# A change to a kernel

A Trainium2 kernel in Tile. Each change is traced through the code before it is run; then its result is given, and at the end why.

## The inputs

From the reference program:

~~~python
D_MODEL = 1024
BATCH = 1
SEQ = 1024
DEPTH = 1
EPS = 1e-6
N_MOD = 6
CONV_WIDTH = D_MODEL
CONV_KERNEL = 31
MLSTM_HEADS = 4
MLSTM_HEAD_DIM = D_MODEL // MLSTM_HEADS
MLSTM_WIDTH = MLSTM_HEADS * MLSTM_HEAD_DIM
QK_CONV = 4
CHUNK = 64
D_FF = ((8 * D_MODEL + 3 * 256 - 1) // (3 * 256)) * 256
N_GLU = 2 * CONV_WIDTH
N_QK = 2 * MLSTM_WIDTH
N_V = MLSTM_WIDTH
N_O = MLSTM_WIDTH
N_IF = 2 * MLSTM_HEADS
N_MERGE = 2 * D_MODEL
N_IN = N_GLU + N_QK + N_V + N_O + N_IF + N_MERGE
IN_SPLITS = (N_GLU, N_GLU + N_QK, N_GLU + N_QK + N_V, N_GLU + N_QK + N_V + N_O,
             N_GLU + N_QK + N_V + N_O + N_IF)
F_BIAS_OFFSET = N_GLU + N_QK + N_V + N_O + MLSTM_HEADS
kernel_name = "hybrid_conformer_mlstm_adaln_block"
~~~

The reference program's inputs, by name, type and shape:

~~~text
x: float32 [1, 1024, 1024]
c: float32 [1, 1024]
w_ada: float32 [1, 1024, 6144]
b_ada: float32 [1, 6144]
norm_mix_g: float32 [1, 1024]
w_in: float32 [1, 1024, 8200]
b_in: float32 [1, 8200]
conv_dw_w: float32 [1, 31, 1024]
conv_dw_b: float32 [1, 1024]
conv_ln_g: float32 [1, 1024]
conv_ln_b: float32 [1, 1024]
w_conv_pw: float32 [1, 1024, 1024]
b_conv_pw: float32 [1, 1024]
qk_conv_w: float32 [1, 4, 2048]
qk_conv_b: float32 [1, 2048]
mlstm_norm_g: float32 [1, 1024]
w_out: float32 [1, 1024, 1024]
norm_ffn_g: float32 [1, 1024]
w_ffn_up: float32 [1, 1024, 5632]
w_ffn_down: float32 [1, 2816, 1024]
final_norm_g: float32 [1024]
~~~

## The kernel

This version passes the check below. Parts that the changes do not touch are left out, as marked.

~~~python
from contextlib import ExitStack
import concourse.bass as bass
import concourse.tile as tile
from concourse import mybir
from concourse.masks import make_identity
from concourse._compat import with_exitstack
F32 = mybir.dt.float32
F32R = mybir.dt.float32r
I32 = mybir.dt.int32
AF = mybir.ActivationFunctionType
OP = mybir.AluOpType
AX = mybir.AxisListType
S = 1024
D = 1024
KT = 8
NH = 4
FF = 2816
FT = FF // 128
EPS = 1e-6
TAPS = 31
PUMP = 6500
SCALE = "vvvvvvva"
EVAC = ("aaaaaaaa", "avaavaav")
ON_POOL = (0, 1)
LATER = 500
EARLY = 0
PACE = 2
KU = 2
PL = "2a 2b 2c 2d 2e 2u 2s 2f"
AT = (6, 9, 12, 15, 33, 33)
KX = 6
MACC = 3
XB = 7
GLU_B = 1024
# ... lines 35 to 39 left out
def hybrid_block(ctx: ExitStack, tc: tile.TileContext, x, c, w_ada, b_ada, norm_mix_g, w_in, b_in,
                 conv_dw_w, conv_dw_b, conv_ln_g, conv_ln_b, w_conv_pw, b_conv_pw, qk_conv_w,
                 qk_conv_b, mlstm_norm_g, w_out, norm_ffn_g, w_ffn_up, w_ffn_down, final_norm_g, out):
    nc = tc.nc
    PSUM = bass.MemoryType.PSUM
    x2, out2 = x[0], out[0]
    wada, win, wpw, wo = w_ada[0], w_in[0], w_conv_pw[0], w_out[0]
    wup, wdn = w_ffn_up[0], w_ffn_down[0]
    const = ctx.enter_context(tc.tile_pool(name="const", bufs=1))
    big = ctx.enter_context(tc.tile_pool(name="big", bufs=8))
    wp = ctx.enter_context(tc.tile_pool(name="wp", bufs=2))
    dram = ctx.enter_context(tc.tile_pool(name="dram", bufs=1, space=bass.MemoryType.DRAM))
    ps = ctx.enter_context(tc.tile_pool(name="ps", bufs=2, space=PSUM))
    def ps_mm():
        return ps.tile([128, 2, 512], F32, name="mm", bufs=2)
    def ps_a():
        return ps.tile([128, 512], F32, name="pa", bufs=1)
    def ps_n():
        return ps.tile([128, 512], F32, name="pn", bufs=1)
    def ps_c():
        return ps.tile([128, 512], F32, name="pc", bufs=2)
    bg = []
    credit = [0.0]
    delay = [LATER]
    def pump(ns):
        credit[0] = min(credit[0] + ns, 1e9) if bg else 0.0
        while bg and credit[0] > 0:
            cost, fn = bg.pop(0)
            at = tc.cur_priority
            tc.cur_priority = at + delay[0]
            fn()
            tc.cur_priority = at
            credit[0] -= cost
    ident = const.tile([128, 128], F32, name="ident")
    make_identity(nc, ident)
    minus_half = const.tile([128, 8], F32, name="minus_half")
    nc.vector.memset(minus_half, -0.5)
    ones_col = const.tile([128, 1], F32, name="ones_col")
    nc.vector.memset(ones_col, 1.0)
    ones_d = const.tile([128, 128], F32, name="ones_d")
    nc.vector.memset(ones_d, 1.0 / D)
    ones_v = const.tile([64, 128], F32R, name="ones_v")
    nc.vector.memset(ones_v.bitcast(F32), 1.0)
    ones16 = ones_col[0:16, 0:1].to_broadcast([16, 256])
    def rsqrt(y, v):
        nc.gpsimd.tensor_tensor(y, v, minus_half[:, 0:v.shape[1]], op=OP.pow)
    def as_rows(ap, n):
        return bass.AP(tensor=ap.tensor, offset=ap.offset, ap=[[128, n], [1, 128]])
    cols = {}
    def param_rows(group, plan, t=None):
        if t is None:
            t = pro.tile([128, 128], F32, name=f"rows{group}")
        if sum(n for _, _, n in plan) < 128:
            nc.vector.memset(t, 0.0)
        at = 0
        for key, ap, n in plan:
            nc.sync.dma_start(t[at:at + n, :], ap)
            at += n
        return group, plan, t
    def param_columns(rows):
        group, plan, t = rows
        p = ps_a()
        nc.tensor.transpose(p[:, 0:128], t, ident)
        n = sum(n for _, _, n in plan)
        col = const.tile([128, n], F32, name=f"col{group}")
        nc.vector.tensor_copy(col, p[:, 0:n])
        at = 0
        for key, ap, n in plan:
            cols[key] = col[:, at:at + n]
            at += n
    def rows_at(ap, first, n):
        return bass.AP(tensor=ap.tensor, offset=ap.offset + first, ap=[[128, n], [1, 128]])
    def load_raw(src, row0, kt, col0):
        raw = wp.tile([128, kt, 128], F32, name="wraw", tag="wraw")
        nc.sync.dma_start(raw, src[row0:row0 + kt * 128, col0:col0 + 128].rearrange("(k p) e -> p k e", p=128))
        return raw
    def load_split(src, row0, kt, col0, hi=None, lo=None, raw=None, eng=None):
        if raw is None:
            raw = load_raw(src, row0, kt, col0)
        if hi is None:
            hi = wp.tile([128, kt, 128], F32R, name="whi", tag="whi")
            lo = wp.tile([128, kt, 128], F32R, name="wlo", tag="wlo")
        nc.scalar.activation(hi, raw, AF.Copy)
        (eng or nc.vector).tensor_sub(lo, raw, hi.bitcast(F32))
        return hi, lo
    HALVES = ((0, 512), (512, 1024))
    def mm_k(acc, k, kt, w, xh, xl, parts=HALVES):
        hi, lo = w
        for lhs, rhs, first, last in ((hi, xh, True, False), (hi, xl, False, False), (lo, xh, False, True)):
            for a, b in parts:
                nc.tensor.matmul(flat(acc)[:, a:b], lhs[:, k, :], rhs[k][:, a:b],
                                 start=(first and k == 0), stop=(last and k == kt - 1))
    def block(src, row0, kt, col0, xh, xl, w=None, busy=0):
        if w is None:
            w = load_split(src, row0, kt, col0)
        acc = ps_mm()
        for k in range(kt):
            mm_k(acc, k, kt, w, xh, xl)
        pump(busy)
        return acc
    def flat(t):
        return t.rearrange("p a b -> p (a b)")
    hh = [big.tile([128, S], F32R, name=f"hh{k}", tag="xa") for k in range(KT)]
    G1 = const.tile([128, KT], F32, name="G1")
    sh1 = const.tile([128, KT], F32, name="sh1")
    prologue = ExitStack()
    pro = prologue.enter_context(tc.tile_pool(name="pro", bufs=1, reuse_waits="tile"))
    rows = pro.tile([128, 8, 128], F32, name="rows", tag="macc", bufs=MACC)
    param_columns(param_rows(1, [("c", as_rows(c, 8), 8)], rows[:, 0]))
    sc_c = const.tile([128, KT], F32, name="sc_c")
    nc.scalar.activation(sc_c, cols["c"], AF.Silu)
    xt = []
    for i in range(4):
        t = pro.tile([128, 2, D], F32, name=f"xt{i}")
# ... lines 154 to 156 left out
    def load_ada(g):
        t = pro.tile([128, KT, 2, 256], F32, name="wad", tag="wad", bufs=4)
        for kh in range(2):
            for i in range(2):
                c0 = i * 1024 + g * 256
                nc.sync.dma_start(t[:, kh * 4:kh * 4 + 4, i, :],
                                  wada[kh * 512:(kh + 1) * 512, c0:c0 + 256].rearrange("(k p) e -> p k e", p=128))
        wad.append(t)
    param_columns(param_rows(6, [("b_ada", as_rows(b_ada, 48), 48), ("mix_g", as_rows(norm_mix_g, 8), 8)], rows[:, 1]))
    load_ada(0)
    WF = nc.gpsimd
    WN = nc.gpsimd
    w_first = []
    for i in range(2):
        w_hi, w_lo = (pro.tile([128, KT, 128], F32R, name=f"wf{i}{j}") for j in range(2))
# ... lines 172 to 176 left out
    def bcol(col0):
        if col0 < IF0:
            return cols["b_lo"][:, col0 // 128:col0 // 128 + 1]
        i = (col0 - MC0) // 128
        return cols["b_hi"][:, i:i + 1]
    def dw_col(j, ct):
        r = j * 8 + ct
        return cols["dw0"][:, r:r + 1] if r < 128 else cols["dw1"][:, r - 128:r - 127]
    rstd = pro.tile([128, 3, 8], F32, name="rstd")
    xT = [big.tile([128, S], F32, name=f"xT{k}", tag="xb") if k < XB else pro.tile([128, S], F32, name=f"xT{k}") for k in range(KT)]
# ... lines 187 to 209 left out
    mod_b = pro.tile([128, 4, 2, 2], F32, name="mod_b")
# ... lines 211 to 215 left out
    def mod_cols(g):
# ... lines 217 to 219 left out
        acc = pro.tile([128, 2, 2, 256], F32, name="macc", tag="macc", bufs=MACC)
# ... lines 221 to 233 left out
    def first_products(g):
        ks = (2 * g, 2 * g + 1)
        steps = [(i, k, n, x) for n, x in ((0, hh), (1, hh), (0, hl)) for k in ks for i in range(2)]
        if g == 3:
            steps.sort(key=lambda step: step[0])
        for i, k, n, x in steps:
            for a, b in HALVES:
                nc.tensor.matmul(flat(first[i])[:, a:b], w_first[i][n][:, k, :], x[k][:, a:b], start=(g == 0 and k == 0 and n == 0 and x is hh),
                                 stop=(g == 3 and k == KT - 1 and x is hl))
    hl = []
    for g in range(4):
        mod_cols(g)
        if g == 2:
            rows = pro.tile([128, 8, 128], F32, name="rows", tag="macc", bufs=MACC)
# ... lines 248 to 256 left out
            bif = const.tile([128, 8], F32, name="bif")
# ... lines 258 to 261 left out
        for k in ks:
            h = xT[k]
            hl.append(big.tile([128, S], F32R, name=f"hl{k}", tag="xb"))
# ... lines 265 to 269 left out
    for rows in later:
        param_columns(rows)
    prologue.close()
    cvp = ExitStack()
    cp = cvp.enter_context(tc.tile_pool(name="cp", bufs=2, side="right", reuse_waits="tile"))
    hap = ExitStack()
    ha = hap.enter_context(tc.tile_pool(name="ha", bufs=1, side="right", reuse_waits="tile"))
    hdp = ExitStack()
    hp = hdp.enter_context(tc.tile_pool(name="hp", bufs=1, side="left", reuse_waits="tile"))
    late = {}
    shift_id = hp.tile([128, 2, 256], F32R, name="shift_id")
# ... lines 281 to 283 left out
    def tmp4():
        return ha.tile([128, S], F32, name="t4", tag="t4", bufs=3)
    conv_d = [dram.tile([128, S], F32, name=f"conv_d{i}") for i in range(8)]
    mc_d = [dram.tile([128, S], F32, name=f"mc_d{i}") for i in range(8)]
    yg_d = [dram.tile([128, S], F32, name=f"yg_d{i}") for i in range(8)]
    def conv_tap(acc, a, j, ct):
        if j == 0:
            nc.scalar.activation(acc, a[:, 0:S], AF.Identity, scale=dw_col(0, ct), bias=cols["dw_b"][:, ct:ct + 1])
        else:
            nc.vector.scalar_tensor_tensor(acc, a[:, j:j + S], dw_col(j, ct), acc, op0=OP.mult, op1=OP.add)
    def glu_post(ct, pa, sg):
        a = cp.tile([128, TAPS - 1 + S], F32, name="a", tag="a", bufs=3)
# ... lines 296 to 298 left out
        def go(j):
            if j == 0:
                if "cv" in late:
                    box.append(late["cv"](ct))
                else:
                    box.append(cp.tile([128, S], F32, name="cacc", tag="cacc", bufs=2))
            conv_tap(box[0], a, j, ct)
            if j == TAPS - 1 and ct not in cv:
                nc.sync.dma_start(conv_d[ct], box[0])
                done.add(ct)
        for j in range(TAPS):
            bg.append((1200, lambda j=j: go(j)))
    def glu_gate(ct, pb):
        sg = tmp4()
        nc.scalar.activation(sg, flat(pb), AF.Sigmoid, bias=bcol(GLU_B + ct * 128))
        return sg
    cv = {}
    done = set()
    def wblock(col0, busy=PUMP, raw=None):
        w = load_split(win, 0, KT, col0, raw=raw, eng=WN if raw is not None else None)
        acc = ps_mm()
        for k in range(KT):
            mm_k(acc, k, KT, w, hh, hl)
            pump(busy / KT)
            yield
        return acc
    def run(steps):
        for _ in steps:
            pass
    def mix(main, filler, n):
        credit = 0.0
        while True:
            tc.cur_priority -= EARLY
            more = next(main, 1) is None
            tc.cur_priority += EARLY
            if not more:
                break
            credit += n
            while credit >= 1:
                next(filler, None)
                credit -= 1
    def glu(ct, raws=(None, None)):
        pb = yield from wblock(GLU_B + ct * 128, raw=raws[0])
        sg = glu_gate(ct, pb)
        pa = yield from wblock(ct * 128, raw=raws[1])
        glu_post(ct, pa, sg)
# ... lines 345 to 347 left out
    Mc, iw, wsc, en, gi, gf = (hp.tile(shape4, F32, name=n) for n in ("Mc", "iw", "wsc", "en", "gi", "gf"))
    ml, dec = (hp.tile([128, 4, 4], F32, name=n) for n in ("ml", "dec"))
    gq = hp.tile([128, 128], F32, name="gq")
# ... lines 351 to 354 left out
    def gates():
        wif_raw = hp.tile([128, KT, 8], F32, name="wif_raw")
        nc.sync.dma_start(wif_raw, win[:, IF0:IF0 + 8].rearrange("(k p) e -> p k e", p=128))
        wif = wp.tile([128, KT, 128], F32R, name="wif", tag="whi")
# ... lines 359 to 375 left out
        gsum = hp.tile([128, 8, 8], F32, name="gsum")
# ... lines 377 to 383 left out
        e1 = hp.tile([128, 32], F32, name="e1")
        z = hp.tile([128, 32], F32, name="z")
        z2 = hp.tile([128, 32], F32, name="z2")
        pl = hp.tile([128, 32], F32, name="pl")
# ... lines 388 to 407 left out
        bT = hp.tile([16, 256], F32, name="bT")
        uT = hp.tile([16, 256], F32, name="uT")
        cmT = hp.tile([16, 256], F32, name="cmT")
# ... lines 411 to 422 left out
        mst = hp.tile([128, 5, 4], F32, name="mst")
# ... lines 424 to 436 left out
    def qk_tile(col0, conv_i, scale, name):
        acc = yield from wblock(col0)
        raw = hp.tile([128, 3 + S], F32, name="qkraw", tag="qkraw")
        nc.gpsimd.memset(raw[:, 0:3], 0.0)
        nc.scalar.activation(raw[:, 3:], flat(acc), AF.Identity, bias=bcol(col0))
        cv = cp.tile([128, S], F32, name="cacc", tag="cacc", bufs=2)
# ... lines 443 to 446 left out
        nc.scalar.activation(cv, cv, AF.Silu, bias=cols["qk_b"][:, conv_i:conv_i + 1])
        hi = hp.tile([128, S], F32R, name=name + "h", tag=name + "h", bufs=2)
        lo = hp.tile([128, S], F32R, name=name + "l", tag=name + "l", bufs=2)
        nc.scalar.activation(hi, cv, AF.Copy, scale=scale)
# ... lines 451 to 455 left out
    def qkv(h):
        vh = hp.tile([128, 8, 258], F32R, name="vh")
        vl = hp.tile([128, 8, 258], F32R, name="vl")
# ... lines 459 to 462 left out
        b_raw, b_hi, b_two = (hp.tile([64, 256], dt, name=n) for n, dt in (("vb_raw", F32), ("vb_hi", F32R), ("vb_two", F32R)))
# ... lines 464 to 469 left out
        def v_weights():
            ws = []
            for kh in range(2):
                raw, hi, lo = (wp.tile([128, KT, 128], dt, name=n, tag=n).rearrange("p (k a) e -> p k (a e)", a=2)
                               for n, dt in (("wraw", F32), ("whi", F32R), ("wlo", F32R)))
                nc.sync.dma_start(raw, win[kh * 512:(kh + 1) * 512, bcols].rearrange("(k p) e -> p k e", p=128))
                nc.scalar.activation(hi, raw, AF.Copy)
                nc.vector.tensor_sub(lo, raw, hi.bitcast(F32))
                ws.append((hi, lo))
            return ws
# ... lines 480 to 505 left out
        return q, k, vh, vl
    def three(p, lh, ll, rh, rl, first, last):
        nc.tensor.matmul(p, lh, rh, start=first, stop=False)
        nc.tensor.matmul(p, lh, rl, start=False, stop=False)
        nc.tensor.matmul(p, ll, rh, start=False, stop=last)
    def decay_mask(h):
        dms = hp.tile([128, 4, 3, 128], F32, name="dms")
# ... lines 513 to 520 left out
        nc.scalar.activation(dms, dms, AF.Exp, scale=-1.0)
# ... lines 522 to 525 left out
    def mlstm(h, hm, q, k, vh, vl, dms):
        C = None
        for c in range(4):
# ... lines 529 to 539 left out
            sch = hp.tile([128, 3, 128], F32R, name="sch", tag="sch")
            scl = hp.tile([128, 3, 128], F32R, name="scl", tag="scl")
# ... lines 542 to 544 left out
            if c < 3:
                kwh = hp.tile([128, 2, 256], F32R, name="kwh", tag="kwh")
                kwl = hp.tile([128, 2, 256], F32R, name="kwl", tag="kwl")
# ... lines 548 to 558 left out
            if c % 2 == 0:
                num4 = hp.tile([128, 4, 258], F32, name="num4")
                st4 = hp.tile([128, 4, 6], F32, name="st4", tag="st4", bufs=2)
                mv4 = hp.tile([128, 4, 2], F32, name="mv4", tag="mv4", bufs=2)
# ... lines 563 to 582 left out
            if c < 3:
                Cn = hp.tile([128, 2, 258], F32, name="Cst", tag="Cst") if c == 0 else C[2]
                Ch = hp.tile([128, 2, 258], F32R, name="Ch", tag="Ch")
                Cl = hp.tile([128, 2, 258], F32R, name="Cl", tag="Cl")
# ... lines 587 to 597 left out
                C = (Ch, Cl, Cn)
            if c % 2 == 0:
                continue
            den = hp.tile([128, 4, 4], F32, name="den", tag="den", bufs=2)
# ... lines 602 to 624 left out
    def om(h, hm):
        for j in range(2):
            e = 2 * h + j
            po = yield from wblock(O0 + e * 128)
            t1 = tmp4()
            nc.scalar.activation(t1, flat(po), AF.Sigmoid, bias=bcol(O0 + e * 128))
            nc.vector.tensor_mul(t1, t1, hm[:, j, :])
            pm = yield from wblock(MM0 + e * 128)
            t2 = tmp4()
            nc.scalar.activation(t2, flat(pm), AF.Sigmoid, bias=bcol(MM0 + e * 128))
            nc.vector.tensor_mul(t1, t1, t2)
            nc.scalar.dma_start(yg_d[e], t1)
    def merge_conv(e, temp, busy=PUMP):
        pm = yield from wblock(MC0 + e * 128, busy)
        sg = temp()
        with tc.high_priority():
            nc.scalar.activation(sg, flat(pm), AF.Sigmoid, bias=bcol(MC0 + e * 128))
        nc.scalar.dma_start(mc_d[e], sg)
    def chain(*gens):
        for g in gens:
            yield from g
    def returned(gen, box):
        box.append((yield from gen))
    FILL = ("g2 g3 m0", "g4 o g5", "g6 o g7", "o m1")
    MCS = 2
    LN0, LN1, LN2, LN3, LN4, LN5 = 12, 2.5, 8, 2, 2, 0
    STEPS = (1.8, 2.8, 2.8, 2.8)
    def filler(item, h, hm):
        if item == "o":
            return om(h - 1, hm)
        i = int(item[1:])
        return glu(i) if item[0] == "g" else merge_conv(i, tmp4)
    hm = None
    for h in range(NH):
        box = []
        if h == 0:
            qkv0 = returned(qkv(0), box)
            mix(gates(), qkv0, 4)
            run(qkv0)
        else:
            run(returned(qkv(h), box))
        dms = decay_mask(h)
        fill = chain(*(filler(item, h, hm) for item in FILL[h].split()))
        hm = ha.tile([128, 2, S], F32, name="hm")
        for _ in range(4):
            next(fill, None)
        mix(mlstm(h, hm, *box[0], dms), fill, STEPS[h])
        run(fill)
    hdp.close()
    aft = ExitStack()
    ap_ = aft.enter_context(tc.tile_pool(name="aft", bufs=1, side="left", reuse_waits="tile"))
    def new_cv(ct):
        cv[ct] = ap_.tile([128, S], F32, name=f"cv{ct}", tag="cv", bufs=8)
        return cv[ct]
    late["cv"] = new_cv
    def reload_conv():
        for ct in range(8):
            if ct in done and ct not in cv:
                nc.sync.dma_start(new_cv(ct), conv_d[ct])
    reload_conv()
    def t4():
        return ap_.tile([128, S], F32, name="t4b", tag="t4b", bufs=6)
    def halves(t, i):
        return t[:, i * 512:(i + 1) * 512]
    def ln_sum():
        csum = t4()
        nc.vector.tensor_add(csum, cv[0], cv[1])
        for ct in range(2, 8):
            nc.vector.tensor_add(csum, csum, cv[ct])
        return csum
    def ln_steps(csum):
        mean = [ps_a(), ps_n()]
        for i in range(2):
            nc.tensor.matmul(mean[i], ones_d, halves(csum, i), start=True, stop=True)
        yield
        ssum = t4()
        for ct in range(8):
            for i in range(2):
                nc.vector.tensor_sub(halves(cv[ct], i), halves(cv[ct], i), mean[i])
            sq = ssum if ct == 0 else t4()
            nc.scalar.activation(sq, cv[ct], AF.Square)
            if ct:
                nc.vector.tensor_add(ssum, ssum, sq)
            yield
        rr = ap_.tile([128, 2, 8], F32, name="lrr")
        pv = ps_a()
        for t in range(8):
            nc.tensor.matmul(pv[:, t:t + 1], ssum[:, t * 128:(t + 1) * 128], ones_d[:, 0:1], start=True, stop=True)
        nc.vector.tensor_scalar(rr[:, 0], pv[:, 0:8], EPS, None, op0=OP.add)
        rsqrt(rr[:, 1], rr[:, 0])
        yield
        rows = [ps_c(), ps_c()]
        for t in range(8):
            nc.tensor.transpose(rows[t // 4][:, (t % 4) * 128:(t % 4) * 128 + 128], rr[:, 1, t:t + 1].to_broadcast([128, 128]), ident)
        for ct in range(8):
            for i in range(2):
                nc.vector.tensor_mul(halves(cv[ct], i), halves(cv[ct], i), rows[i])
            nc.scalar.activation(cv[ct], cv[ct], AF.Silu, bias=cols["ln_b"][:, ct:ct + 1], scale=cols["ln_g"][:, ct:ct + 1])
            nc.scalar.activation(ah[:, ct, :], cv[ct], AF.Copy)
            nc.vector.tensor_sub(al[:, ct, :], cv[ct], ah[:, ct, :].bitcast(F32))
            yield
    fill = om(3, hm)
    for _ in range(LN0):
        next(fill, None)
    delay[0] = 0
    pump(10 ** 9)
    credit[0] = 0.0
    reload_conv()
    csum = ln_sum()
    run(fill)
    hap.close()
    cvp.close()
    a2 = ExitStack()
    ap2 = a2.enter_context(tc.tile_pool(name="aft2", bufs=1, side="right", reuse_waits="tile"))
    ah = ap2.tile([128, KT, S], F32R, name="ah")
    al = ap2.tile([128, KT, S], F32R, name="al")
    fill = chain(*(merge_conv(e, t4, 0) for e in range(MCS, 8)))
    for _ in range(LN2):
        next(fill, None)
    mix(ln_steps(csum), fill, LN3)
    run(fill)
    modc = const.tile([128, 4, KT], F32, name="modc")
    def ada_task(ch, half):
        box = {}
        def step(k2):
            if k2 == 0:
                box["acc"] = ap_.tile([128, 512], F32, name="aacc", tag="act", bufs=3)
            acc = box["acc"]
            w = ap_.tile([128, 2, 512], F32, name="awt", tag="cv", bufs=8)
            c0 = (2 + ch) * 1024 + half * 512
            nc.sync.dma_start(w, wada[k2 * 256:(k2 + 1) * 256, c0:c0 + 512].rearrange("(k p) e -> p k e", p=128))
            for i in range(2):
                k = 2 * k2 + i
                if k == 0:
                    nc.vector.tensor_scalar(acc, w[:, i], sc_c[:, 0:1], None, op0=OP.mult)
                else:
                    nc.vector.scalar_tensor_tensor(acc, w[:, i], sc_c[:, k:k + 1], acc, op0=OP.mult, op1=OP.add)
            if k2 == 3:
                p = ps_a()
                for i in range(4):
                    nc.tensor.transpose(p[:, i * 128:(i + 1) * 128], acc[:, i * 128:(i + 1) * 128], ident)
                o = modc[:, ch, half * 4:half * 4 + 4]
                nc.vector.tensor_reduce(o, p.rearrange("p (i d) -> p i d", i=4), axis=AX.X, op=OP.add)
                b0 = (2 + ch) * 8 + half * 4
                nc.vector.tensor_add(o, o, cols["b_ada"][:, b0:b0 + 4])
        for k2 in range(4):
            bg.append((1300, lambda k2=k2: step(k2)))
    for ch in range(4):
        for half in range(2):
            ada_task(ch, half)
    ahk = [ah[:, k, :] for k in range(KT)]
    alk = [al[:, k, :] for k in range(KT)]
    yt = [[[big.tile([128, 2, 512], F32R, name=f"y{q}{i}{k}", tag="xa" if q == 0 else "xb") for k in range(4)]
           for i in range(2)] for q in range(2)]
    for e in range(8):
        sg, yg = t4(), t4()
        nc.scalar.dma_start(sg, mc_d[e])
        nc.scalar.dma_start(yg, yg_d[e])
        pc = block(wpw, 0, KT, e * 128, ahk, alk, busy=6000)
        nc.vector.scalar_tensor_tensor(sg, flat(pc), cols["pw_b"][:, e:e + 1], sg, op0=OP.add, op1=OP.mult)
        nc.vector.tensor_add(sg, sg, yg)
        for q in range(2):
            y_hi, y_lo = (yt[q][i][e // 2][:, e % 2, :] for i in range(2))
            nc.scalar.activation(y_hi, sg[:, q * 512:(q + 1) * 512], AF.Copy)
            nc.vector.tensor_sub(y_lo, sg[:, q * 512:(q + 1) * 512], y_hi.bitcast(F32))
    pump(10 ** 9)
    credit[0] = 0.0
    g1, sh2, sc2, g2 = (modc[:, i, :] for i in range(4))
    mrow_d = [dram.tile([8, 128], F32, name=f"mrow_d{i}") for i in range(2)]
    p = ps_a()
    mrow = ap_.tile([8, 2, 128], F32, name="mrow", tag="act", bufs=3)
    for i, t in enumerate((g1, g2)):
        nc.tensor.transpose(p[0:8, i * 128:(i + 1) * 128], t, ident)
    nc.scalar.activation(mrow, p[0:8, 0:256].rearrange("p (i d) -> p i d", i=2), AF.Copy)
    for i in range(2):
        nc.sync.dma_start(mrow_d[i], mrow[:, i])
    def mod_row(i, t):
        nc.sync.dma_start(t, mrow_d[i].rearrange("(o k) d -> o (k d)", o=1).to_broadcast([128, D]))
    G2 = const.tile([128, KT], F32, name="G2")
    nc.vector.scalar_tensor_tensor(G2, sc2, 1.0, cols["ffn_g"], op0=OP.add, op1=OP.mult)
    a2.close()
    aft.close()
    x1_d = [dram.tile([128, D], F32, name=f"x1_d{i}") for i in range(8)]
    act_d = dram.tile([128, FT, S], F32, name="act_d")
    trs = ExitStack()
    tp = trs.enter_context(tc.tile_pool(name="tp", bufs=1, side="right", reuse_waits="tile"))
    ups = ExitStack()
    up_ = ups.enter_context(tc.tile_pool(name="up", bufs=1, reuse_waits="tile"))
    def k4(name):
        return up_.tile([128, S], F32, name=name, tag="k4", bufs=2)
    def kx(name):
        return up_.tile([128, D], F32, name=name, tag="kx", bufs=KX)
    def k2(name, dt=F32):
        return up_.tile([128, 512], dt, name=name, tag="k2", bufs=6)
    def krow(name):
        return up_.tile([128, D], F32, name=name, tag="krow", bufs=1)
    Bh = [big.tile([128, 2, 512], F32R, name=f"Bh{k}", tag="xa") for k in range(4)]
    Bl = [big.tile([128, 2, 512], F32R, name=f"Bl{k}", tag="xa") for k in range(4)]
    Th = [tp.tile([128, 4, 512], F32R, name=f"Th{k}") for k in range(4)]
    Tl = [tp.tile([128, 4, 512], F32R, name=f"Tl{k}") for k in range(4)]
    Dh = [tp.tile([128, 512], F32R, name=f"Dh{k}") for k in range(4)]
    Dl = [tp.tile([128, 512], F32R, name=f"Dl{k}") for k in range(4)]
    def rsqrt_mean(ss):
        v, y = ss[:, 2:3], ss[:, 3:4]
        nc.vector.tensor_add(v, ss[:, 0:1], ss[:, 1:2])
        nc.vector.tensor_scalar(v, v, 1.0 / D, EPS, op0=OP.mult, op1=OP.add)
        rsqrt(y, v)
        return y
    def w_out_part(q, eh, xs, ss, banks):
        es = slice(eh * 512, (eh + 1) * 512)
        if eh == 0:
            for t in range(4):
                x = kx("x1")
                nc.scalar.dma_start(x, x2[(4 * q + t) * 128:(4 * q + t + 1) * 128, :])
                xs.append(x)
        for kk in range(4):
            raw, hi, lo = (wp.tile([128, KT, 128], dt, name=n, tag=n).rearrange("p (k a) e -> p k (a e)", a=4)
                           for n, dt in (("wraw", F32), ("whi", F32R), ("wlo", F32R)))
            nc.sync.dma_start(raw, wo[kk * 256:(kk + 1) * 256, es].rearrange("(k p) e -> p k e", p=128))
            nc.scalar.activation(hi, raw, AF.Copy)
            nc.vector.tensor_sub(lo, raw, hi.bitcast(F32))
            y_hi, y_lo = (yt[q][j][kk] for j in range(2))
            for t in range(4):
                ts_ = slice(t * 128, (t + 1) * 128)
                for k in range(2):
                    nc.tensor.matmul(banks[t], y_hi[:, k, ts_], hi[:, k, :], start=(kk == 0 and k == 0), stop=False)
                    nc.tensor.matmul(banks[t], y_lo[:, k, ts_], hi[:, k, :], start=False, stop=False)
                    nc.tensor.matmul(banks[t], y_hi[:, k, ts_], lo[:, k, :], start=False, stop=(kk == 3 and k == 1))
                yield
        for t in range(4):
            x = xs[t][:, es]
            nc.vector.tensor_mul(banks[t], banks[t], g1row[:, es])
            nc.vector.tensor_add(x, x, banks[t])
            nc.scalar.activation(banks[t], x, AF.Square, accum_out=ss[:, t, eh:eh + 1])
            if eh == 1:
                nc.sync.dma_start(x1_d[4 * q + t], xs[t])
                nc.scalar.activation(xs[t], xs[t], AF.Copy, scale=rsqrt_mean(ss[:, t]))
        yield
    def h2_parts(q, kp, xs):
        cs = slice(q * 256, (q + 1) * 256)
        bb = k4("bb").rearrange("p (i c) -> p i c", i=2)
        for i in range(2):
            k = kp + 4 * i
            p = ps_c()
            for t in range(4):
                nc.tensor.transpose(p[:, t * 128:(t + 1) * 128], xs[t][:, k * 128:(k + 1) * 128], ident)
            nc.scalar.activation(bb[:, i], p, AF.Identity, scale=G2[:, k:k + 1], bias=sh2[:, k:k + 1])
        b11, b12, b21, b22 = (bb[:, i, j * 256:(j + 1) * 256] for i in range(2) for j in range(2))
        nc.scalar.activation(Bh[kp][:, :, cs], bb[:, :, 0:256], AF.Copy)
        nc.scalar.activation(Dh[kp][:, cs], b22, AF.Copy)
        nc.vector.tensor_sub(Bl[kp][:, :, cs], bb[:, :, 0:256], Bh[kp][:, :, cs].bitcast(F32))
        tt = k4("tt").rearrange("p (i c) -> p i c", i=4)
        nc.vector.tensor_sub(tt[:, 0], b12, b11)
        nc.vector.tensor_sub(tt[:, 1], b22, tt[:, 0])
        nc.vector.tensor_sub(tt[:, 2], b22, b12)
        nc.vector.tensor_sub(tt[:, 3], b21, tt[:, 1])
        nc.scalar.activation(Th[kp][:, :, cs], tt, AF.Copy)
        nc.vector.tensor_sub(Dl[kp][:, cs], b22, Dh[kp][:, cs].bitcast(F32))
        nc.vector.tensor_sub(Tl[kp][:, :, cs], tt, Th[kp][:, :, cs].bitcast(F32))
    def on(f, n):
        return nc.gpsimd if f"{f}{n}" in PL.split() else nc.vector
    def up_sums(f):
        v = lambda t: t.rearrange("p (k e) -> p k e", k=KT)
        g = wp.tile([128, KT, 128], F32, name="graw", tag="wraw")
        nc.sync.dma_start(g, wup[:, f * 128:(f + 1) * 128].rearrange("(k p) e -> p k e", p=128))
        u = v((kx if f < KU else k4)("uraw"))
        nc.sync.dma_start(u, wup[:, FF + f * 128:FF + (f + 1) * 128].rearrange("(k p) e -> p k e", p=128))
        gh = wp.tile([128, KT, 128], F32R, name="gh", tag="whi")
        gl = wp.tile([128, KT, 128], F32R, name="gl", tag="wlo")
        nc.scalar.activation(gh, g, AF.Copy)
        on(f, "a").tensor_sub(gl, g, gh.bitcast(F32))
        s3 = k2("s3").rearrange("p (k e) -> p k e", k=4)
        on(f, "b").tensor_sub(s3, g[:, 0:4], u[:, 0:4])
        on(f, "c").tensor_add(u[:, 0:4], u[:, 0:4], u[:, 4:8])
        on(f, "d").tensor_sub(g[:, 0:4], u[:, 0:4], g[:, 0:4])
        on(f, "e").tensor_sub(g[:, 4:8], g[:, 4:8], g[:, 0:4])
        return (gh, gl), u, g, s3
    def up_split(f, parts):
        gw, u, g, s3 = parts
        out = [gw]
        for name, t in (("u", u), ("s", g)):
            hi = big.tile([128, KT, 128], F32R, name=name + "h", tag="xb")
            lo = big.tile([128, KT, 128], F32R, name=name + "l", tag="xb")
            nc.scalar.activation(hi, t, AF.Copy)
            on(f, name).tensor_sub(lo, t, hi.bitcast(F32))
            out.append((hi, lo))
        hi, lo = (k2(n, F32R).rearrange("p (k e) -> p k e", k=4) for n in ("s3h", "s3l"))
        nc.scalar.activation(hi, s3, AF.Copy)
# ... lines 913 to 915 left out
    PART = {1: (0, 0, "B", 0), 2: (0, 4, "B", 1), 3: (2, 4, "D", 0), 4: (1, 4, "T", 3), 5: (1, 0, "T", 0),
            6: (2, 0, "T", 1), 7: (3, 0, "T", 2)}
    def product(w, i, o, cs):
        wi, k0, kind, part = PART[i]
        hi, lo = w[wi]
# ... lines 921 to 930 left out
    def up_run(f, w, half=None):
        n = 512 if half is None else 256
        cs = slice(0, 512) if half is None else slice(half * 256, half * 256 + 256)
        if half is None:
            cg, cu = ([t[:, i * 512:(i + 1) * 512] for i in range(2)] for t in (kx("cg"), kx("cu")))
        else:
            c = kx("cgu")
            cg, cu = ([c[:, j * 512 + i * 256:j * 512 + i * 256 + 256] for i in range(2)] for j in range(2))
        c11, c12, c21, c22 = cg + cu
        m1, m2 = ps_mm(), ps_mm()
        p = {1: m1[:, 0], 5: m1[:, 1], 2: m2[:, 0], 7: m2[:, 1], 6: ps_a(), 3: ps_n() if half is None else ps_c(), 4: ps_c()}
        p = {i: t[:, 0:n] for i, t in p.items()}
        su = krow("su")
        s1, u2 = su[:, 0:n], su[:, 512:512 + n]
        product(w, 1, p[1], cs)
        nc.scalar.activation(s1, p[1], AF.Copy)
        product(w, 2, p[2], cs)
        nc.vector.tensor_add(c11, s1, p[2])
        yield
        product(w, 6, p[6], cs)
        nc.vector.tensor_add(u2, s1, p[6])
        product(w, 5, p[5], cs)
        nc.vector.tensor_add(c12, u2, p[5])
        product(w, 7, p[7], cs)
        nc.vector.tensor_add(c21, u2, p[7])
        nc.vector.tensor_add(c22, c21, p[5])
        product(w, 3, p[3], cs)
        nc.vector.tensor_add(c12, c12, p[3])
        product(w, 4, p[4], cs)
        nc.vector.tensor_add(c21, c21, p[4])
        for i in range(2):
            nc.scalar.activation(cg[i], cg[i], AF.Silu)
            nc.vector.tensor_mul(cg[i], cg[i], cu[i])
            dst = act_d[:, f, :].rearrange("p (a b c) -> p b a c", a=2, b=2)
            if half is None:
                (nc.sync if f == FT - 1 else nc.scalar).dma_start(dst[:, i], cg[i].rearrange("p (a c) -> p a c", a=2))
            else:
                nc.scalar.dma_start(dst[:, i, half, :], cg[i])
        yield
    groups = [4, 4, 6, 8]
    def down_raw(f, raw, row):
        nc.sync.dma_start(raw, wdn[f * 128:(f + 1) * 128, :])
        nc.vector.tensor_mul(raw, raw, row)
        return raw
    def down_split(gidx, i, raw):
        if gidx == 2:
            hi, lo = (fp.tile([128, D], F32R, name=f"fb{j}", tag=f"fb{j}", bufs=6) for j in range(2))
        else:
            tag = "xa" if gidx == 0 or (gidx == 3 and i < 4) else "xb"
            hi, lo = (big.tile([128, D], F32R, name=f"fa{j}", tag=tag) for j in range(2))
        nc.scalar.activation(hi, raw, AF.Copy)
        nc.vector.tensor_sub(lo, raw, hi.bitcast(F32))
        return hi, lo
    def act_split(f0, nf, t):
        raw, hi, lo = (wp.tile([128, KT, 128], dt, name=n, tag=n)[:, 0:nf, :]
                       for n, dt in (("wraw", F32), ("whi", F32R), ("wlo", F32R)))
        nc.sync.dma_start(raw, act_d[:, f0:f0 + nf, t * 128:(t + 1) * 128])
        nc.scalar.activation(hi, raw, AF.Copy)
        nc.vector.tensor_sub(lo, raw, hi.bitcast(F32))
        return hi, lo
    xs0, xs1 = [], []
    ss0, ss1 = (up_.tile([128, 4, 4], F32, name=f"ss{i}") for i in range(2))
    g1row = krow("g1row")
    mod_row(0, g1row)
    def banks(n):
        if n == 0:
            m = [ps_mm(), ps_mm()]
            return [m[i // 2][:, i % 2] for i in range(4)]
        if n == 1:
            return [ps_a(), ps_n(), ps_c(), ps_c()]
        m = ps_mm()
        return [ps_a(), ps_n(), m[:, 0], m[:, 1]]
    run(w_out_part(0, 0, xs0, ss0, banks(0)))
    run(w_out_part(0, 1, xs0, ss0, banks(1)))
    tasks = [lambda kp=kp: h2_parts(0, kp, xs0) for kp in range(4)] + [lambda f=f: sums.append(up_sums(f)) for f in range(2)]
    sums = []
    steps = chain(w_out_part(1, 0, xs1, ss1, banks(0)), w_out_part(1, 1, xs1, ss1, banks(2)))
    for n in range(34):
        next(steps)
        for at, task in zip(AT, tasks):
            if at == n:
                task()
    w0 = up_split(0, sums[0])
    r0 = up_run(0, w0, 0)
    next(r0)
    w1 = up_split(1, sums[1])
    next(r0)
    h2_parts(1, 0, xs1)
    r1 = up_run(1, w1, 0)
    next(r1)
    h2_parts(1, 1, xs1)
    next(r1)
    h2_parts(1, 2, xs1)
    h2_parts(1, 3, xs1)
    for f, w in ((0, w0), (1, w1)):
        for _ in up_run(f, w, 1):
            pass
    w = up_split(2, up_sums(2))
    for f in range(2, FT):
        w_f, w = w, up_split(f + 1, up_sums(f + 1)) if f + 1 < FT else None
        if f == FT - 1:
            row = kx("g2row")
            mod_row(1, row)
            raws = [down_raw(i, k4("draw"), row) for i in range(2)]
        steps = up_run(f, w_f)
        next(steps)
        if f == FT - 1:
            raws += [down_raw(i, kx("draw"), row) for i in (2, 3)]
            wd = [down_split(0, i, raw) for i, raw in enumerate(raws)]
        next(steps)
    ups.close()
    trs.close()
    fp = ctx.enter_context(tc.tile_pool(name="fp", bufs=1, reuse_waits="tile"))
    def load_x1(t):
        x = fp.tile([128, D], F32, name=f"x1_{t}")
        nc.scalar.dma_start(x, x1_d[t])
        return x
    x1 = []
    grow, g2row = (fp.tile([128, D], F32, name=n) for n in ("grow", "g2row"))
    mod_row(1, g2row)
    ss = fp.tile([128, 8, 4], F32, name="ssf")
    def write_out(t, last):
        r = rsqrt_mean(ss[:, t])
        o = fp.tile([128, D], F32, name="o", tag="o", bufs=2)
        for i in range(2):
            cs = slice(i * 512, (i + 1) * 512)
            nc.vector.scalar_tensor_tensor(o[:, cs], x1[t][:, cs], r, grow[:, cs], op0=OP.mult, op1=OP.mult)
            nc.sync.dma_start(out2[t * 128:(t + 1) * 128, cs], o[:, cs])
    f0 = 0
    for gidx, nf in enumerate(groups):
        his, los = zip(*wd)
        wd = []
        if gidx == 1:
            nc.scalar.dma_start(grow, bass.AP(tensor=final_norm_g.tensor, offset=final_norm_g.offset, ap=[[0, 128], [1, D]]))
        for t in range(8):
            hi, lo = act_split(f0, nf, t)
            if gidx == 0:
                x1.append(load_x1(t))
            p = ps_mm()
            for e in range(2):
                es = slice(e * 512, (e + 1) * 512)
                for i in range(nf):
                    nc.tensor.matmul(p[:, e], hi[:, i, :], his[i][:, es], start=(i == 0), stop=False)
                    nc.tensor.matmul(p[:, e], lo[:, i, :], his[i][:, es], start=False, stop=False)
                    nc.tensor.matmul(p[:, e], hi[:, i, :], los[i][:, es], start=False, stop=(i == nf - 1))
                if gidx == 3:
                    nc.vector.tensor_add(x1[t][:, es], x1[t][:, es], p[:, e])
                    nc.scalar.activation(p[:, e], x1[t][:, es], AF.Square, accum_out=ss[:, t, e:e + 1])
            if gidx < 3:
                nc.vector.tensor_add(x1[t], x1[t], flat(p))
                nn = groups[gidx + 1]
                for i in range(len(wd), min(nn, (t + 1) * PACE)):
                    wd.append(down_split(gidx + 1, i, down_raw(f0 + nf + i, fp.tile([128, D], F32, name="draw", tag="draw", bufs=2), g2row)))
            else:
                write_out(t, t == 7)
        f0 += nf
_INS = ['x', 'c', 'w_ada', 'b_ada', 'norm_mix_g', 'w_in', 'b_in', 'conv_dw_w', 'conv_dw_b', 'conv_ln_g',
        'conv_ln_b', 'w_conv_pw', 'b_conv_pw', 'qk_conv_w', 'qk_conv_b', 'mlstm_norm_g', 'w_out',
        'norm_ffn_g', 'w_ffn_up', 'w_ffn_down', 'final_norm_g']
_OUTS = [((1, 1024, 1024), 'float32')]
def kernel(**inputs):
# ... lines 1092 to 1095 left out
    from concourse.bass_utils import run_bass_kernel_spmd as _run
    nc = _bacc.Bacc("TRN2", target_bir_lowering=False, num_devices=1, dynamic_dma_scratch_size=1024)
    arrays, args = {}, []
    for name in _INS:
        a = _np.ascontiguousarray(inputs[name])
        arrays[f"in_{name}_dram"] = a
        args.append(nc.dram_tensor(f"in_{name}_dram", a.shape, _mybir.dt.from_np(a.dtype), kind="ExternalInput").ap())
    for i, (shape, dtype) in enumerate(_OUTS):
        dt = _mybir.dt.from_np(_np.dtype(dtype))
        args.append(nc.dram_tensor(f"out_{i}_dram", shape, dt, kind="ExternalOutput").ap())
# ... lines 1106 to 1111 left out
~~~

## The check

Each version is built for the chip and then run in the instruction-level simulator with its race detector on. The run must end, and the outputs must be finite and agree with the reference within bounds. A version can fail by a data race, a semaphore race, a deadlock, NaN or inf, wrong values, a read of memory that it has not written, or a refusal by the build. The simulator fills memory that was never written with NaN and refuses most reads of bytes that still belong to an earlier tile. Tile gives a tile its slot at its first write; tiles of one tag take their slots in the order in which the code first writes them, while other ready work may be reordered; a deadlock over slots is found when the kernel is built.

## Change 1, to the kernel above

~~~diff
--- before.py
+++ after.py
@@ -24,9 +24,13 @@
 ON_POOL = (0, 1)
 LATER = 500
 EARLY = 0
+T4B = 5
+AWT = 4
+ADA = 8000
+PW = 6000
 PACE = 2
 KU = 2
-PL = "2a 2b 2c 2d 2e 2u 2s 2f"
+PL = ""
 AT = (6, 9, 12, 15, 33, 33)
 KX = 6
 MACC = 3
@@ -683,7 +687,7 @@
                 nc.sync.dma_start(new_cv(ct), conv_d[ct])
     reload_conv()
     def t4():
-        return ap_.tile([128, S], F32, name="t4b", tag="t4b", bufs=6)
+        return ap_.tile([128, S], F32, name="t4b", tag="t4b", bufs=T4B)
     def halves(t, i):
         return t[:, i * 512:(i + 1) * 512]
     def ln_sum():
@@ -731,18 +735,6 @@
     credit[0] = 0.0
     reload_conv()
     csum = ln_sum()
-    run(fill)
-    hap.close()
-    cvp.close()
-    a2 = ExitStack()
-    ap2 = a2.enter_context(tc.tile_pool(name="aft2", bufs=1, side="right", reuse_waits="tile"))
-    ah = ap2.tile([128, KT, S], F32R, name="ah")
-    al = ap2.tile([128, KT, S], F32R, name="al")
-    fill = chain(*(merge_conv(e, t4, 0) for e in range(MCS, 8)))
-    for _ in range(LN2):
-        next(fill, None)
-    mix(ln_steps(csum), fill, LN3)
-    run(fill)
     modc = const.tile([128, 4, KT], F32, name="modc")
     def ada_task(ch, half):
         box = {}
@@ -750,7 +742,7 @@
             if k2 == 0:
                 box["acc"] = ap_.tile([128, 512], F32, name="aacc", tag="act", bufs=3)
             acc = box["acc"]
-            w = ap_.tile([128, 2, 512], F32, name="awt", tag="cv", bufs=8)
+            w = ap_.tile([128, 2, 512], F32, name="awt", tag="awt", bufs=AWT)
             c0 = (2 + ch) * 1024 + half * 512
             nc.sync.dma_start(w, wada[k2 * 256:(k2 + 1) * 256, c0:c0 + 512].rearrange("(k p) e -> p k e", p=128))
             for i in range(2):
@@ -772,6 +764,18 @@
     for ch in range(4):
         for half in range(2):
             ada_task(ch, half)
+    run(fill)
+    hap.close()
+    cvp.close()
+    a2 = ExitStack()
+    ap2 = a2.enter_context(tc.tile_pool(name="aft2", bufs=1, side="right", reuse_waits="tile"))
+    ah = ap2.tile([128, KT, S], F32R, name="ah")
+    al = ap2.tile([128, KT, S], F32R, name="al")
+    fill = chain(*(merge_conv(e, t4, ADA) for e in range(MCS, 8)))
+    for _ in range(LN2):
+        next(fill, None)
+    mix(ln_steps(csum), fill, LN3)
+    run(fill)
     ahk = [ah[:, k, :] for k in range(KT)]
     alk = [al[:, k, :] for k in range(KT)]
     yt = [[[big.tile([128, 2, 512], F32R, name=f"y{q}{i}{k}", tag="xa" if q == 0 else "xb") for k in range(4)]
@@ -780,7 +784,7 @@
         sg, yg = t4(), t4()
         nc.scalar.dma_start(sg, mc_d[e])
         nc.scalar.dma_start(yg, yg_d[e])
-        pc = block(wpw, 0, KT, e * 128, ahk, alk, busy=6000)
+        pc = block(wpw, 0, KT, e * 128, ahk, alk, busy=PW)
         nc.vector.scalar_tensor_tensor(sg, flat(pc), cols["pw_b"][:, e:e + 1], sg, op0=OP.add, op1=OP.mult)
         nc.vector.tensor_add(sg, sg, yg)
         for q in range(2):
@@ -826,8 +830,7 @@
     Dl = [tp.tile([128, 512], F32R, name=f"Dl{k}") for k in range(4)]
     def rsqrt_mean(ss):
         v, y = ss[:, 2:3], ss[:, 3:4]
-        nc.vector.tensor_add(v, ss[:, 0:1], ss[:, 1:2])
-        nc.vector.tensor_scalar(v, v, 1.0 / D, EPS, op0=OP.mult, op1=OP.add)
+        nc.vector.scalar_tensor_tensor(v, ss[:, 0:1], EPS, ss[:, 1:2], op0=OP.add, op1=OP.add)
         rsqrt(y, v)
         return y
     def w_out_part(q, eh, xs, ss, banks):
@@ -855,7 +858,7 @@
             x = xs[t][:, es]
             nc.vector.tensor_mul(banks[t], banks[t], g1row[:, es])
             nc.vector.tensor_add(x, x, banks[t])
-            nc.scalar.activation(banks[t], x, AF.Square, accum_out=ss[:, t, eh:eh + 1])
+            nc.scalar.activation(banks[t], x, AF.Square, scale=1.0 / 32, accum_out=ss[:, t, eh:eh + 1])
             if eh == 1:
                 nc.sync.dma_start(x1_d[4 * q + t], xs[t])
                 nc.scalar.activation(xs[t], xs[t], AF.Copy, scale=rsqrt_mean(ss[:, t]))
@@ -1031,13 +1034,12 @@
         if f == FT - 1:
             row = kx("g2row")
             mod_row(1, row)
-            raws = [down_raw(i, k4("draw"), row) for i in range(2)]
+            raws = [down_raw(i, (k4 if i < 2 else kx)("draw"), row) for i in range(4)]
         steps = up_run(f, w_f)
         next(steps)
+        next(steps)
         if f == FT - 1:
-            raws += [down_raw(i, kx("draw"), row) for i in (2, 3)]
             wd = [down_split(0, i, raw) for i, raw in enumerate(raws)]
-        next(steps)
     ups.close()
     trs.close()
     fp = ctx.enter_context(tc.tile_pool(name="fp", bufs=1, reuse_waits="tile"))
@@ -1048,14 +1050,28 @@
     x1 = []
     grow, g2row = (fp.tile([128, D], F32, name=n) for n in ("grow", "g2row"))
     mod_row(1, g2row)
-    ss = fp.tile([128, 8, 4], F32, name="ssf")
-    def write_out(t, last):
-        r = rsqrt_mean(ss[:, t])
+    ss = fp.tile([128, 8, 6], F32, name="ssf")
+    def finish(t, p):
+        parts = [(0, 512), (512, 1024)] if t < 7 else [(0, 512), (512, 768), (768, 1024)]
+        x = x1[t]
         o = fp.tile([128, D], F32, name="o", tag="o", bufs=2)
-        for i in range(2):
-            cs = slice(i * 512, (i + 1) * 512)
-            nc.vector.scalar_tensor_tensor(o[:, cs], x1[t][:, cs], r, grow[:, cs], op0=OP.mult, op1=OP.mult)
-            nc.sync.dma_start(out2[t * 128:(t + 1) * 128, cs], o[:, cs])
+        at = ss[:, t]
+        for i, (a, b) in enumerate(parts):
+            yield a, b
+            nc.vector.tensor_add(x[:, a:b], x[:, a:b], flat(p)[:, a:b])
+            nc.scalar.activation(flat(p)[:, a:b], x[:, a:b], AF.Square, scale=1.0 / 32, accum_out=at[:, i:i + 1])
+            nc.vector.tensor_mul(o[:, a:b], x[:, a:b], grow[:, a:b])
+            if i == 1:
+                nc.vector.scalar_tensor_tensor(at[:, 3:4], at[:, 0:1], EPS, at[:, 1:2], op0=OP.add, op1=OP.add)
+            if i == 2:
+                nc.vector.tensor_add(at[:, 3:4], at[:, 3:4], at[:, 2:3])
+        rsqrt(at[:, 4:5], at[:, 3:4])
+        r = at[:, 4:5]
+        rows = out2[t * 128:(t + 1) * 128, :]
+        nc.vector.tensor_scalar(o[:, 0:512], o[:, 0:512], r, None, op0=OP.mult)
+        nc.sync.dma_start(rows[:, 0:512], o[:, 0:512])
+        nc.scalar.activation(o[:, 512:1024], o[:, 512:1024], AF.Copy, scale=r)
+        nc.sync.dma_start(rows[:, 512:1024], o[:, 512:1024])
     f0 = 0
     for gidx, nf in enumerate(groups):
         his, los = zip(*wd)
@@ -1067,22 +1083,17 @@
             if gidx == 0:
                 x1.append(load_x1(t))
             p = ps_mm()
-            for e in range(2):
-                es = slice(e * 512, (e + 1) * 512)
+            for a, b in (finish(t, p) if gidx == 3 else HALVES):
+                o = flat(p)[:, a:b]
                 for i in range(nf):
-                    nc.tensor.matmul(p[:, e], hi[:, i, :], his[i][:, es], start=(i == 0), stop=False)
-                    nc.tensor.matmul(p[:, e], lo[:, i, :], his[i][:, es], start=False, stop=False)
-                    nc.tensor.matmul(p[:, e], hi[:, i, :], los[i][:, es], start=False, stop=(i == nf - 1))
-                if gidx == 3:
-                    nc.vector.tensor_add(x1[t][:, es], x1[t][:, es], p[:, e])
-                    nc.scalar.activation(p[:, e], x1[t][:, es], AF.Square, accum_out=ss[:, t, e:e + 1])
+                    nc.tensor.matmul(o, hi[:, i, :], his[i][:, a:b], start=(i == 0), stop=False)
+                    nc.tensor.matmul(o, lo[:, i, :], his[i][:, a:b], start=False, stop=False)
+                    nc.tensor.matmul(o, hi[:, i, :], los[i][:, a:b], start=False, stop=(i == nf - 1))
             if gidx < 3:
                 nc.vector.tensor_add(x1[t], x1[t], flat(p))
                 nn = groups[gidx + 1]
                 for i in range(len(wd), min(nn, (t + 1) * PACE)):
                     wd.append(down_split(gidx + 1, i, down_raw(f0 + nf + i, fp.tile([128, D], F32, name="draw", tag="draw", bufs=2), g2row)))
-            else:
-                write_out(t, t == 7)
         f0 += nf
 _INS = ['x', 'c', 'w_ada', 'b_ada', 'norm_mix_g', 'w_in', 'b_in', 'conv_dw_w', 'conv_dw_b', 'conv_ln_g',
         'conv_ln_b', 'w_conv_pw', 'b_conv_pw', 'qk_conv_w', 'qk_conv_b', 'mlstm_norm_g', 'w_out',
~~~

### Trace

1. The diff in order.
 - Constants: `T4B = 5`, `AWT = 4`, `ADA = 8000`, `PW = 6000`; `PL = ""` moves the f=2 sums and splits from Pool to Vector.
 - `t4()`: tag `t4b` goes from 6 slots to 5.
 - `modc`, `ada_task` and the eight task registrations move ahead of `run(fill)`, `hap.close()`, `cvp.close()` and the opening of `aft2`.
 - `awt` leaves tag `cv` (8 slots) for its own tag `awt` with 4 slots, in pool `aft`.
 - `merge_conv(e, t4, ADA)` now pumps; `busy=PW` has the same value, 6000.
 - `rsqrt_mean`: one `scalar_tensor_tensor`, with the 1/D folded into `scale=1.0 / 32` of the Square.
 - Last up pass: four `down_raw` before `up_run`, `down_split` after both `next(steps)`.
 - `ss` becomes `[128, 8, 6]`; `write_out` becomes the generator `finish`, and the last matmul loop walks its column ranges.

2. `PL = ""`. `on(f, n)` returns `nc.vector` for every f, because `"".split()` is empty. The operands are SBUF tiles (`g`, `u`, `s3`, `gh`, `hi`), all legal on Vector. Closed.

3. Do the moved tasks run on the right bytes? `ada_task` reads `sc_c` and `cols["b_ada"]`, both written in the prologue, and `wada` from DRAM. `bg` was drained by `pump(10 ** 9)` before, so only the 32 ada steps (8 tasks of 4) enter it. The first om leftovers pump 6500/8 = 812.5 per step. The six merges (e = 2 to 7) pump 8000 each, 48000 against 32 × 1300 = 41600. The later `pump(10 ** 9)` drains any rest before `g1, sh2, sc2, g2` are used. Every column of `modc` is written first. Closed.

4. PSUM tag `pa` has one slot. In `ln_steps`, `mean[0]` is held over yields, and an ada step with `k2 == 3` may ask for `ps_a()` in between. Can that lock? The ada transposes need the slot of `mean[0]`, which is released after the eight `tensor_sub` pairs. Those subs need `cv[ct]` and the mean matmuls, nothing from ada. Ready work may pass the waiting transposes, so the subs go ahead. `pv` then follows in the tag after the ada tiles, whose `tensor_reduce` needs only the transposes. No cycle appears there.

5. Tag `t4b` with 5 slots. Live at once are `csum`, `ssum`, one or two `sq`, and the merge `sg`. `csum` ends after the mean matmuls. `ssum` lasts until the `pv` matmuls, each `sq` until its add, each `sg` until its DMA to `mc_d`. That is at most about four that cannot retire by themselves. In the pw loop `sg, yg` take two per trip, so 5 slots hold two trips and one more. No cycle found.

6. Does the space hold? `awt` no longer shares the `cv` slots, so `aft` grows. One `awt` tile is 2 × 512 × 4 = 4096 bytes, times 4 = 16384; `t4b` loses one slot of 4096. The net is +12288 bytes per partition. The pools open together while `aft2` is open are counted in bytes:
 - `big`: tags `xa` and `xb`, 8 slots of 4096 each: 65536.
 - `wp`: `wraw`, `whi`, `wlo`, 2 slots of 4096 each: 24576.
 - `aft`: `cv` 8 × 4096 = 32768; `t4b` 5 × 4096 = 20480; `awt` 16384; `act` 3 × 2048 = 6144; `lrr` 64. Sum 75840.
 - `aft2`: `ah` and `al`, each 8 × 1024 × 4 = 32768: 65536.
 Total 231488 bytes without `const`. The Trainium skill's SBUF page puts the active size at 224 KiB per partition, which is 229376. The sum is 2112 bytes over, even with no DMA scratch and no `const` subtracted. `const` adds `ident` 512, `ones_d` 512, `ones_v` 512 and the parameter columns (`dw0`/`dw1` alone 248 × 4 = 992 bytes).

7. Does that count contradict the passing version? There it is 231488 − 12288 = 219200, leaving 10176 bytes for `const` and the scratch, which `dynamic_dma_scratch_size=1024` keeps small. The up phase gives a second check: `up` has `k4` 8192, `kx` 24576, `k2` 12288, `krow` 4096, about 49 KB; `tp` has `Th` and `Tl` 65536 and `Dh` and `Dl` 16384. With `big` and `wp` that is 221184 plus `ss`, still under 229376. The counts agree with a passing build, and only the new total crosses the line.

8. Could any of those pools be closed or shared at that moment? `hdp` closed before `aft` opened, and `hap` and `cvp` close before `aft2` opens; none is in the sum. `aft.close()` comes after `a2.close()`, so `aft` and `aft2` overlap. `big` and `wp` live in `ctx`. Inside `aft`, `cv` is read until the last `nc.vector.tensor_sub(al[:, ct, :], cv[ct], ...)`, while ada steps write `awt` and merges write `t4b`. A smaller peak through sharing is not available: `awt` was the one sharer of `cv`, and the diff takes that away.

9. The remaining hunks, briefly. (x/32)² summed is sum/1024, so adding EPS and the second part gives the mean plus EPS; the values hold. In `finish`, the generator resumes after the matmuls of its range, so the add reads finished sums. For t = 7 the ranges 512:768 and 768:1024 share a bank: the second `start=True` clears written-bits over the bank, but the first range is complete by then. `at[:, 2:3]` is written before `i == 2` reads it. The `rsqrt` on Pool takes SBUF only. In the last up pass, `kx` needs `g2row`, two `draw`, `cg` and `cu`: five of six slots.

10. Weighing. The arithmetic around the norm and the output holds, and the PSUM and slot orders close. The `aft` and `aft2` pools together with `big` and `wp` need 231488 bytes before `const`, against 229376 physical. That is met at allocation, on every schedule, before any simulation. The forecast is a refusal by the build for lack of SBUF space.

Verdict before the run: the build refuses it (chance of passing: 4 in 100).

### Result

The version was refused by the build.

~~~text
ValueError: Not enough space for pool "aft2" with 64 kb per partition, max_allocated=0 in MemoryType.SB. There was 56.96875 kb per partition left
  Pool allocated at kernel.py:771
  line 1118, in kernel: hybrid_block(tc, *args)
~~~

## Trying a fix

Step 6 found it. Pool "aft2" needs 64 kb for `ah` and `al`; 56.96875 kb is left, so 7200 bytes are missing: its 2112 plus 5088 for `const` and scratch. `AWT = 4` overfills; two 4096-byte slots fewer free 8192 and keep `awt` off `cv`.

~~~diff
--- before.py
+++ after.py
@@ -26,5 +26,5 @@
 EARLY = 0
 T4B = 5
-AWT = 4
+AWT = 2
 ADA = 8000
 PW = 6000
~~~

With `AWT = 2`, 65.1328125-0.1640625 = 64.96875 kb is left for the 64 kb pool, a margin of 992 bytes. An `awt` tile retires after its two Vector operations, so two slots form no cycle. The remaining risk is what the refusal hid: ada transposes waiting on tag `pa` between the uses of `mean[0]`, or the three ranges in `finish`. Both read as sound. Chance of passing: 84 in 100.

The patched version passed the check.

The pass confirms that two `awt` slots fewer make `aft2` fit; the patched version was not run on a chip. The fault is cured, and the own tag stays. The patch gives up two of the four `awt` slots. `AWT = 3` with `T4B = 4` would free the same bytes, untested. The two terms of "65.1328125-0.1640625" stand in no message; the message's 56.96875 plus the 8 kb freed gives the same 64.96875. No hunk was tested alone.

## Why change 1 failed

Pools that are open together must fit in one partition. That rule is in the message; the Trainium skill's SBUF page supplies the physical size that step 6 uses. Before the change `awt` borrowed the eight `cv` slots and took no bytes of its own, and the ada steps were queued after `ln_steps` had run, so those slots were first written for `awt` after the `cv` readers in code order.

The trace in hindsight. The forecast of a refusal was right, and step 6 decided it. Step 7's total for the version before the change, with the same `const` and scratch added, fits with 5088 bytes to spare. The byte total of `const` was left open because some lines are left out, and the verdict did not need it. The refusal settled nothing about the PSUM and slot arguments of steps 4 and 5. The patched version was built and run with them in place, one `pa` slot and five `t4b` slots included, and no deadlock or race appeared. No second fault showed.

To carry over. When a change gives a tile its own tag instead of borrowing another's slots, and a later pool opens while that pool is still open, add up every open pool in bytes at that opening. A smaller `bufs` elsewhere may return less than the new tag takes.
